# Two-layer transformer with attention, convolution, dense FFN, pooling and mixture of experts

A Trainium2 kernel in raw Bass, and a series of changes to it. Each change is traced through the code, then its result is given.

Weights stream into a ring of seven SBUF slots and are handled in pieces of 1024 columns: the scalar engine writes a float32r high part, the vector engine the remainder, and the tensor engine sums three products per tile in PSUM tensors `Y` and `G`. Each expert pass of the mixture-of-experts loop has 21 chunks and 84 pieces, with the high and low rings running four pieces ahead of the matmuls. The tokens of a pass are gathered by a one-hot matmul and split into `xg_hi` and `xg_lo` during the pass before, or ahead of the loop for the first; the pass runs the gate, up and down projections, and its result is scattered back into `tok` during the following pass, while the last result is added to `h` behind the loop. Eight passes always run, and eight more run when an expert holds over 128 tokens. Ordering between engines comes from explicit counting semaphores such as `pe_piece`, `hi_done`, `lo_done`, `xhi_done`, `xlo_done` and `scat_add`.

## The inputs

The reference program's inputs, by name, type and shape:

~~~text
x: float32 [1, 256, 1024]
p: float32 [2, 1, 256, 256]
norm_mix: float32 [2, 1024]
norm_ffn: float32 [2, 1024]
w_in: float32 [1, 1024, 1792]
q_norm: float32 [1, 64]
k_norm: float32 [1, 64]
conv_w: float32 [1, 31, 512]
conv_b: float32 [1, 512]
conv_ln_g: float32 [1, 512]
conv_ln_b: float32 [1, 512]
w_out: float32 [1, 1024, 1024]
ffn_wg: float32 [1, 1024, 2816]
ffn_wu: float32 [1, 1024, 2816]
ffn_wd: float32 [1, 2816, 1024]
pool_w: float32 [1, 4, 256, 256]
pool_scale: float32 [1, 1024]
router_w: float32 [1, 1024, 8]
moe_wg: float32 [1, 8, 1024, 3584]
moe_wu: float32 [1, 8, 1024, 3584]
moe_wd: float32 [1, 8, 3584, 1024]
ple_norm: float32 [2, 1024]
ple_gate_w: float32 [2, 1024, 1024]
ple_proj: float32 [2, 256, 1024]
~~~

## The kernel

This version passes the check below. Parts that the changes do not touch are left out, as marked.

~~~python
import concourse.bass as bass
import numpy as np
from concourse import mybir
F32 = mybir.dt.float32
F32R = mybir.dt.float32r
I32 = mybir.dt.int32
U32 = mybir.dt.uint32
ALU = mybir.AluOpType
ACT = mybir.ActivationFunctionType
AX = mybir.AxisListType
P = 128
D = 1024
SEQ = 256
T = SEQ // P
KT = D // P
GRID_W = 64
HEADS, KV_HEADS, HEAD_DIM = 8, 2, 64
HALF = HEAD_DIM // 2
QK = (HEADS + KV_HEADS) * HEAD_DIM
CONV_CH, CONV_W = 512, 31
CT = CONV_CH // P
PAD = CONV_W // 2
POOL_WINDOWS = (2, 4, 8, 16)
FFN = 2816
NE, EF = 8, 3584
PLE = 256
EPS = 1e-6
COLS = 512
ROWS = 4
PIECE = 1024
CHUNK = 4 * PIECE
RING = 7
AHEAD = 4
FREE_AFTER = 4
NOWHERE = -1000.0
C_IDENT, C_IOTA, C_MEAN, C_ONES, C_BEFORE, C_COS, C_SIN, C_END = 0, 128, 256, 384, 512, 640, 704, 768
V_GAINS, V_CONV_W = 0, 6 * KT
V_CONV_B = V_CONV_W + CT * CONV_W
V_LN_G, V_LN_B, V_ROUTER = V_CONV_B + CT, V_CONV_B + 2 * CT, V_CONV_B + 3 * CT
V_END = V_ROUTER + KT * NE
# ... lines 41 to 52 left out
    return out
def expert_chunks():
    groups = EF // COLS
    out = []
    for j in range(groups + 1):
        if j < groups:
            out += [("moe_wg", j), ("moe_wu", j)]
        if j >= 1:
            out.append(("moe_wd", j - 1))
    return out
DENSE = dense_chunks()
EXPERT = expert_chunks()
TAIL_GATE = (2, 4, 2)
RAW = (1, 2, 4, 5)
SCALED = (0, 3)
EARLY = 20
DIAGS = 6
ND, NX = len(DENSE), len(EXPERT)
GROUPS = EF // COLS
XP = 4 * NX
ITERS = 2 * NE
FIRST = [sum(c[3] for c in DENSE[:n]) for n in range(ND + 1)]
PB = FIRST[ND]
PT = PB + ITERS * XP
assert NX % RING == 0 and XP % AHEAD == 0
def slot_of(n):
    return n if n < FREE_AFTER else n - FREE_AFTER if n < 2 * FREE_AFTER else (n - FREE_AFTER) % RING
def fills_of(n):
    return sum(slot_of(m) == slot_of(n) for m in range(n + 1))
def last_piece_before(n):
    before = [m for m in range(n) if slot_of(m) == slot_of(n)]
    return FIRST[before[-1] + 1] if before else None
XSLOT = [slot_of(ND + i) for i in range(NX)]
XFILL = [sum(slot_of(m) == XSLOT[i] for m in range(ND)) + 1 + sum(XSLOT[q] == XSLOT[i] for q in range(i))
         for i in range(NX)]
PER = NX // RING
def kernel_program(nc, a, out):
    def sb(name, shape, dt=F32):
        return nc.alloc_sbuf_tensor(name, shape, dt)
    def sem(name):
        return nc.alloc_semaphore(name)
# ... lines 94 to 100 left out
    h = sb("h", [P, T, D])
    tok = sb("tok", [P, T, D])
    misc = sb("misc", [P, 2304])
    cst = sb("cst", [P, C_END])
# ... lines 105 to 130 left out
    def carve(n):
        taken[0] += n
        assert taken[0] <= (RING - FREE_AFTER) * CHUNK
        return scratch[:, taken[0] - n:taken[0]]
# ... lines 135 to 153 left out
    def diag_of(c, k):
        return (diag_early if k < EARLY else diag_late)[:, (c - 2) * DIAGS + k % DIAGS, :]
    def diag_used(k):
        return k - DIAGS + 1 if k < EARLY or k >= EARLY + DIAGS else 0
# ... lines 158 to 163 left out
    def p_views(mT):
        return [mT[:, 0:2, :].rearrange("p k (t n) -> p k t n", t=T),
                mT[:, :, P:SEQ].rearrange("p (k b) n -> p k b n", k=2)[:, :, 2:4, :]]
# ... lines 167 to 174 left out
    Y = nc.alloc_psum_tensor("Y", [P, 4, 512], F32)
    G = nc.alloc_psum_tensor("G", [P, 4, 512], F32)
# ... lines 177 to 228 left out
    def moe_source(name, j, e):
        w = a[name][0]
        if name == "moe_wd":
            return w[bass.ds(e, 1), j * COLS:(j + 1) * COLS, :].rearrange("o (r p) n -> p (o r) n", p=P), ROWS, D
        return w[bass.ds(e, 1), :, j * COLS:(j + 1) * COLS].rearrange("o (k p) n -> p (o k) n", p=P), KT, COLS
    def piece_at(buf, n, width):
        return buf[:, n % AHEAD, :].rearrange("p (r n) -> p r n", n=width)
# ... lines 236 to 238 left out
    def _(sp):
        def load(n_slot, src, rows, width):
            dst = ring[:, n_slot, 0:rows * width].rearrange("p (r n) -> p r n", r=rows)
            sp.dma_start(dst, src).then_inc(slot_in[n_slot], 16)
        for t in range(T):
            sp.dma_start(h[:, t, :], a["x"][0, t * P:(t + 1) * P, :]).then_inc(x_in[t], 16)
        for n, chunk in enumerate(DENSE):
# ... lines 246 to 250 left out
            load(slot_of(n), *dense_source(*chunk))
        def expert_loads(first, last, base):
            with sp.Fori(first, last) as it:
                for i, (name, j) in enumerate(EXPERT):
                    before = PB + 4 * (i - RING + 1) if i >= RING else FIRST[ND - RING + i + 1]
                    sp.wait_ge(lo_done, it * XP + before)
                    load(XSLOT[i], *moe_source(name, j, it - base))
        def tail_load(m):
            k0 = sum(TAIL_GATE[:m])
            off = 2 * PIECE if m == 0 else 0
            dst = ring[:, XSLOT[m], off:off + TAIL_GATE[m] * PIECE].rearrange("p (r n) -> p r n", n=D)
            ins = sp.dma_start(dst, a["ple_gate_w"][1, k0 * P:(k0 + TAIL_GATE[m]) * P, :].rearrange("(r p) n -> p r n", p=P))
            if m:
                ins.then_inc(slot_in[XSLOT[m]], 16)
                return
            ins.then_inc(tail_in, 16)
            sp.wait_ge(tail_in, 16)
            load(XSLOT[0], a["ple_proj"][1].rearrange("(r p) n -> p r n", p=P), 2, D)
# ... lines 269 to 291 left out
    def _(act):
        small = [(cst[:, :], a["consts"]), (vec[:, :], a["vectors"]),
                 (qk_gain, a["qk_gain"].broadcast_to([P, QK]))]
        for dst, src in small:
            act.dma_start(dst, src).then_inc(small_in, 16)
        n_small = 16 * 3
        def hi(n, chunk_sem=None, value=None, where=None):
            if chunk_sem is not None:
                act.wait_ge(chunk_sem, value)
            act.activation(hi_ring[:, n % AHEAD, :], where, ACT.Copy).then_inc(hi_done, 1)
        did = [0]
        def hi_upto(last):
            while did[0] <= min(last, PB - 1):
                n = did[0]
                c = max(m for m in range(ND) if FIRST[m] <= n)
                s = slot_of(c)
                if n >= AHEAD:
                    act.wait_ge(pe_piece, n - AHEAD + 1)
                off = (n - FIRST[c]) * PIECE
                hi(n, slot_in[s], 16 * fills_of(c), ring[:, s, off:off + PIECE])
                did[0] += 1
            for q in range(max(did[0] - PB, 0), last - PB + 1):
                act.wait_ge(pe_piece, PB + q - AHEAD + 1)
                hi(PB + q, slot_in[XSLOT[0]], 16 * XFILL[0], ring[:, XSLOT[0], q * PIECE:(q + 1) * PIECE])
                did[0] += 1
        def norm(i):
            act.activation(std[:, i, 0:1], eps[:, 0:1], ACT.Sqrt).then_inc(warm, 1)
            act.wait_ge(warm, i + 1)
            for t in range(T):
                act.wait_ge(h_ready, T * i + t + 1) if i else act.wait_ge(x_in[t], 16)
                act.activation(tok[:, t, :], h[:, t, :], ACT.Square, accum_out=ss[:, i, t:t + 1]).then_inc(ss_done, 1)
                act.wait_ge(ss_done, T * i + t + 1)
                act.activation(std[:, i, t:t + 1], ss[:, i, t:t + 1], ACT.Sqrt, bias=eps[:, 0:1], scale=1.0 / D).then_inc(std_done, 1)
        def norm_hi(i, bank=G8):
            for k in range(KT):
                act.wait_ge(tr_done, KT * i + (k | 1) + 1)
                act.activation(xT_hi[:, k, :], bank[:, k, :], ACT.Copy, scale=gains[:, i, k:k + 1]).then_inc(nhi_done, 1)
# ... lines 329 to 335 left out
        act.activation(sig_b, G8[:, 4:8, :], ACT.Sigmoid).then_inc(sig_done, 1)
        def diagonals(first, last):
            for k in range(first, min(last, CONV_W)):
                if diag_used(k) > 0:
                    act.wait_ge(conv_mm_a, diag_used(k))
                act.activation(diag_of(3, k), ident, ACT.Copy, scale=conv_w[:, 3, k:k + 1]).then_inc(diag_a, 1)
# ... lines 342 to 356 left out
        for i in range(HEADS + 2):
# ... lines 358 to 364 left out
            if 1 <= i <= HEADS:
                act.wait_ge(pt_done, i)
                act.activation(probT[:, (i - 1) % 2, :, :],
                               Y[:, 2 + (i - 1) % 2, :].rearrange("p (k n) -> p k n", k=2), ACT.Copy).then_inc(pt_copied, 1)
            if i >= 3 and i % 2 == 1:
                c = (i - 3) // 2
                act.wait_ge(o_done, c + 1)
# ... lines 372 to 394 left out
        def p_high(i):
            act.wait_ge(ptok_tr, i + 1)
            act.activation(pT_hi[i], p_bank[i].rearrange("p k (t n) -> p k t n", t=T), ACT.Copy).then_inc(p_hi, 1)
# ... lines 398 to 417 left out
        def gate(i, norm_i, gate_end):
            act.wait_ge(rstd_done, T * (norm_i + 1))
            for b in range(2 * T):
                if b < 2 * T - 1:
                    act.wait_ge(bank_done, 3 * (2 + i) + b + 1)
                else:
                    act.wait_ge(pe_piece, gate_end)
                act.activation(tok[:, b // 2, (b % 2) * 512:(b % 2 + 1) * 512], Y[:, b, :], ACT.Sigmoid,
                               scale=rstd[:, norm_i, b // 2:b // 2 + 1]).then_inc(sig_gate, 1)
        g0 = [n for n in range(ND) if DENSE[n][0] == "proj0"][0]
# ... lines 428 to 430 left out
        norm(2)
        hi_upto(FIRST[g0 + 3] - 3 + AHEAD)
        gate(0, 2, FIRST[g0 + 3])
        norm(3)
        hi_upto(FIRST[g0 + 3] - 1 + AHEAD)
        act.activation(rw_hi[:, :, :], rw, ACT.Copy).then_inc(rw_hi_done, 1)
        norm_hi(3)
        act.wait_ge(tr_done, 4 * KT)
        act.dma_start(scale_row, a["pool_scale"][0:1, :].broadcast_to([P, D])).then_inc(scale_in, 16)
        hi_upto(PB - 2 + AHEAD)
        norm_hi(4)
        norm(4)
        hi_upto(PB - 1 + AHEAD)
        act.wait_ge(route_v, 1)
        act.activation(rt[:, 48:50], rt[:, 46:48], ACT.Exp).then_inc(gap_exp, 1)
        def gathered_hi(value, first=0, last=KT):
            act.wait_ge(gath_mm, value)
            for k in range(first, last):
                src = (G[:, 3, :], Y[:, 2, :])[k // 4][:, (k % 4) * P:(k % 4 + 1) * P]
                act.activation(xg_hi[:, k, :], src, ACT.Copy, scale=gains[:, 4, k:k + 1]).then_inc(xhi_done, 1)
        gathered_hi(1)
        def experts(first, last):
            with act.Fori(first, last) as it:
                for q in range(XP):
                    n = q + AHEAD
                    c, nxt = (n // 4) % NX, n // XP
                    act.wait_ge(pe_piece, it * XP + (PB + q + 1))
                    if n % 4 == 0:
                        act.wait_ge(slot_in[XSLOT[c]], it * (16 * PER) + 16 * (XFILL[c] + PER * nxt))
                    hi(PB + n, None, None, ring[:, XSLOT[c], (n % 4) * PIECE:(n % 4 + 1) * PIECE])
                    name, j = EXPERT[q // 4]
                    s = q % 4
                    if name == "moe_wg" and s == 3:
                        if j >= 1:
                            act.wait_ge(at_mm, it * GROUPS + j)
                            act.activation(aT_hi[:, (j - 1) % 2, :, :], G[:, 2, :].rearrange("p (f n) -> p f n", f=4),
                                           ACT.Copy).then_inc(at_hi, 1)
                        act.wait_ge(pe_piece, it * XP + (PB + q + 1))
                        act.activation(x_act, G[:, 0, :], ACT.Silu).then_inc(xsilu, 1)
                    if name == "moe_wu" and s == 3 and j == 3:
                        act.wait_ge(sp_mm, it + 1)
                        act.activation(spread, Y[:, 3, 0:SEQ], ACT.Copy).then_inc(sp_out, 1)
                    if name == "moe_wd" and j == GROUPS - 2:
                        gathered_hi(it + 2, 2 * s, 2 * s + 2)
                    if name == "moe_wd" and s == 2 and j == GROUPS - 2:
                        act.wait_ge(at_mm, it * GROUPS + GROUPS)
                        act.activation(aT_hi[:, (GROUPS - 1) % 2, :, :], G[:, 2, :].rearrange("p (f n) -> p f n", f=4),
                                       ACT.Copy).then_inc(at_hi, 1)
                    if name == "moe_wd" and s == 3 and j == GROUPS - 1:
                        act.wait_ge(pe_piece, it * XP + (PB + q + 1))
                        act.activation(y_sb, Y[:, 0:2, :].rearrange("p b n -> p (b n)"), ACT.Copy).then_inc(y_out, 1)
        experts(0, NE)
        act.wait_ge(tabs_done, 1)
        n_most = act.value_load(most[0:1, 0:1])
        with act.If(n_most > P):
            experts(NE, ITERS)
        with act.Else():
            for s, base, per in ((hi_done, PB + AHEAD, XP), (y_out, 1, 1), (sp_out, 1, 1)):
                act.wait_ge(s, base + NE * per)
                act.sem_inc(s, NE * per)
            act.nop()
        tdid = [AHEAD]
        def tail_upto(last):
            while tdid[0] <= last:
                q = tdid[0]
                c = q // 4
                act.wait_ge(pe_piece, PT + q - AHEAD + 1)
                if q % 4 == 0:
                    act.wait_ge(slot_in[XSLOT[c]], 16 * (XFILL[c] + PER * ITERS))
                hi(PT + q, None, None, ring[:, XSLOT[c], (q % 4) * PIECE:(q % 4 + 1) * PIECE])
                tdid[0] += 1
# ... lines 502 to 508 left out
    def _(dve):
        chain = [0]
        def link(ins):
            chain[0] += 1
            ins.then_inc(chain_v, 1)
            dve.wait_ge(chain_v, chain[0])
        def lo(n, where):
            dve.tensor_tensor(lo_ring[:, n % AHEAD, :], where, hi_ring[:, n % AHEAD, :].bitcast(F32),
                              ALU.subtract).then_inc(lo_done, 1)
        did = [0]
        def lo_upto(last):
            while did[0] <= last:
                n = did[0]
                dve.wait_ge(hi_done, n + 1)
                if n < PB:
                    c = max(m for m in range(ND) if FIRST[m] <= n)
                    off = (n - FIRST[c]) * PIECE
                    lo(n, ring[:, slot_of(c), off:off + PIECE])
                else:
                    lo(n, ring[:, XSLOT[0], (n - PB) * PIECE:(n - PB + 1) * PIECE])
                did[0] += 1
        def factor(i, t):
            dve.wait_ge(std_done, T * i + t + 1)
            dve.reciprocal(rstd[:, i, t:t + 1], std[:, i, t:t + 1]).then_inc(rstd_done, 1)
        def norm(i):
            for t in range(T):
                factor(i, t)
                dve.wait_ge(rstd_done, T * i + t + 1)
                dve.tensor_scalar(tok[:, t, :], h[:, t, :], rstd[:, i, t:t + 1], None, ALU.mult).then_inc(tok_done, 1)
        def norm_lo(i, bank=G8):
            for k in range(KT):
                dve.wait_ge(nhi_done, KT * i + (k | 1) + 1)
                dve.scalar_tensor_tensor(out=xT_lo[:, k, :], in0=bank[:, k, :], scalar=gains[:, i, k:k + 1],
                                         in1=xT_hi[:, k, :].bitcast(F32), op0=ALU.mult, op1=ALU.subtract).then_inc(nlo_done, 1)
        def add_rows(i, use=None, end=None):
            for t in range(T):
                if use is not None:
                    dve.wait_ge(bank_done, 3 * use + 2) if t == 0 else dve.wait_ge(pe_piece, end)
                dve.tensor_tensor(h[:, t, :], h[:, t, :], Y[:, 2 * t:2 * t + 2, :].rearrange("p b n -> p (b n)"),
                                  ALU.add).then_inc(h_ready, 1)
            dve.wait_ge(h_ready, T * (i + 1))
        dve.memset(eps[:, :], EPS).then_inc(eps_set, 1)
# ... lines 551 to 560 left out
        def tap(n):
            k, c = taps[n]
            if k == 0:
                dve.tensor_scalar(conv[:, c, :], upad[:, c, 0:SEQ], conv_w[:, c, 0:1], conv_b[:, c:c + 1],
                                  ALU.mult, ALU.add).then_inc(conv_v, 1)
            else:
                dve.wait_ge(conv_v, n - 1)
                dve.scalar_tensor_tensor(out=conv[:, c, :], in0=upad[:, c, k:k + SEQ], scalar=conv_w[:, c, k:k + 1],
                                         in1=conv[:, c, :], op0=ALU.mult, op1=ALU.add).then_inc(conv_v, 1)
        nt = 0
        for n in range(8, 14):
# ... lines 572 to 577 left out
        link(dve.tensor_tensor(sq, qk, qk, ALU.mult))
        dve.tensor_reduce(s_small[:, 0:20], sq.rearrange("p t (n f) -> p (t n) f", f=HEAD_DIM), AX.X, ALU.add).then_inc(qk_ss, 1)
        dve.wait_ge(qk_std, 1)
        link(dve.reciprocal(s_small[:, 0:20], s_small[:, 20:40]))
# ... lines 582 to 647 left out
        def p_low(i):
            dve.wait_ge(p_hi, i + 1)
            dve.tensor_tensor(pT_lo[i], p_bank[i].rearrange("p k (t n) -> p k t n", t=T), pT_hi[i].bitcast(F32),
                              ALU.subtract).then_inc(p_lo, 1)
        last_group = max(c[2] for c in DENSE if c[0] == "ffn_wg")
        for n in range(6, ND):
# ... lines 654 to 678 left out
        for t in range(T):
            dve.wait_ge(bank_done, 3 * 1 + 2) if t == 0 else dve.wait_ge(pe_piece, FIRST[g0])
            dve.scalar_tensor_tensor(out=h[:, t, :], in0=Y[:, 2 * t:2 * t + 2, :].rearrange("p b n -> p (b n)"),
                                     scalar=rstd[:, 1, t:t + 1], in1=h[:, t, :], op0=ALU.mult, op1=ALU.add).then_inc(h_ready, 1)
        dve.wait_ge(h_ready, T * 3)
        def gate(i):
            for b in range(2 * T):
                t, c = b // 2, slice((b % 2) * 512, (b % 2 + 1) * 512)
                dve.wait_ge(sig_gate, 2 * T * i + b + 1)
                link(dve.tensor_tensor(tok[:, t, c], tok[:, t, c], G[:, b, :], ALU.mult))
                ins = dve.tensor_tensor(h[:, t, c], h[:, t, c], tok[:, t, c], ALU.add)
                if i:
                    ins.then_inc(gated, 1)
                elif b % 2:
                    ins.then_inc(h_ready, 1)
# ... lines 694 to 707 left out
        for s in range(2):
            c = slice(s * 512, (s + 1) * 512)
            dve.wait_ge(pe_piece, PB - 1 + s)
            for t in range(T):
                dve.tensor_tensor(tok[:, t, c], Y[:, 2 * t + s, :], scale_row[:, c], ALU.mult).then_inc(scaled, 1)
            for t in range(T):
                dve.wait_ge(scaled, T * s + t + 1)
                dve.tensor_tensor(h[:, t, c], h[:, t, c], tok[:, t, c], ALU.add).then_inc(h_ready if s else pooled, 1)
        norm_lo(4)
        for t in range(T):
# ... lines 718 to 745 left out
        link(ins)
        dve.tensor_tensor(mask, hot1, hot2, ALU.add).then_inc(mask_done, 1)
        dve.wait_ge(gap_exp, 1)
        link(dve.tensor_scalar(one_more, ex, 1.0, None, ALU.add))
        link(dve.reciprocal(p1, one_more))
        link(dve.tensor_tensor(p2, p1, ex, ALU.mult))
# ... lines 752 to 754 left out
        for t in range(T):
            ins = dve.scalar_tensor_tensor(out=gate_a[:, t, :], in0=hot2[:, t, :], scalar=p2[:, t:t + 1], in1=gate_a[:, t, :],
                                           op0=ALU.mult, op1=ALU.add)
        link(ins)
        for s in range(2):
            dve.tensor_copy(gate_tab[:, :, s * NE:(s + 1) * NE], gate_a)
        dve.memset(gate_tab[:, :, ITERS:], 0.0)
        dve.memset(slot_tab[:, :, ITERS:], NOWHERE)
        dve.wait_ge(mask_done, 1)
        dve.wait_ge(rank_mm, 1)
        ranks = Y[:, 1, 0:16].rearrange("p (t e) -> p t e", t=T)
        link(dve.scalar_tensor_tensor(out=rank1, in0=ranks, scalar=-NOWHERE, in1=mask, op0=ALU.add, op1=ALU.mult))
        for s in range(2):
            dve.tensor_scalar(slot_tab[:, :, s * NE:(s + 1) * NE], rank1, NOWHERE - s * P, None, ALU.add)
        link(dve.tensor_reduce(top_count, Y[:, 2, 0:8], AX.X, ALU.max))
        link(dve.tensor_copy(most[:, :], top_count))
        dve.sem_inc(tabs_done, 1)
        def gathered_lo(value, first=0, last=KT):
            for k in range(first, last):
                dve.wait_ge(xhi_done, value + (k | 3) + 1)
                src = (G[:, 3, :], Y[:, 2, :])[k // 4][:, (k % 4) * P:(k % 4 + 1) * P]
                dve.scalar_tensor_tensor(out=xg_lo[:, k, :], in0=src, scalar=gains[:, 4, k:k + 1],
                                         in1=xg_hi[:, k, :].bitcast(F32), op0=ALU.mult, op1=ALU.subtract).then_inc(xlo_done, 1)
        def picks(it):
            for t in range(T):
                slot = slot_tab[:, t, bass.ds(it, 1)]
                dve.tensor_scalar(pick[:, t, :], iota, slot, rstd[:, 4, t:t + 1], ALU.is_equal, ALU.mult).then_inc(pick_done, 1)
                dve.tensor_scalar(pick_gated[:, t, :], iota, slot, gate_tab[:, t, bass.ds(it, 1)], ALU.is_equal, ALU.mult).then_inc(pick_done, 1)
        picks(0)
        lo_upto(PB - 1 + AHEAD)
        gathered_lo(0)
        def experts(first, last):
            with dve.Fori(first, last) as it:
                for q in range(XP):
                    n = q + AHEAD
                    c = (n // 4) % NX
                    dve.wait_ge(hi_done, it * XP + (PB + n + 1))
                    lo(PB + n, ring[:, XSLOT[c], (n % 4) * PIECE:(n % 4 + 1) * PIECE])
                    name, j = EXPERT[q // 4]
                    s = q % 4
                    def at_low(j):
                        dve.wait_ge(at_hi, it * GROUPS + (j + 1))
                        dve.tensor_tensor(aT_lo[:, j % 2, :, :], G[:, 2, :].rearrange("p (f n) -> p f n", f=4),
                                          aT_hi[:, j % 2, :, :].bitcast(F32), ALU.subtract).then_inc(at_lo, 1)
                    if name == "moe_wg" and s == 3:
                        if j >= 1:
                            at_low(j - 1)
                        else:
                            dve.wait_ge(scat_mm, it + 1)
                            dve.wait_ge(scat_add, it * 4 + 1)
                    u = q - 3
                    if 0 <= u < 4:
                        acc = tok[:, u // 2, (u % 2) * 512:(u % 2 + 1) * 512]
                        dve.tensor_tensor(acc, acc, (G[:, 3, :], Y[:, 2, :], Y[:, 3, :], G[:, 2, :])[u], ALU.add).then_inc(scat_add, 1)
                    if name == "moe_wu" and s == 0 and j == 5:
                        dve.wait_ge(sp_mm, it + 1)
                        picks(it + 1)
                    if name == "moe_wu" and s == 3:
                        dve.wait_ge(pe_piece, it * XP + (PB + q + 1))
                        dve.wait_ge(xsilu, it * GROUPS + (j + 1))
                        dve.tensor_tensor(x_act, x_act, G[:, 1, :], ALU.mult).then_inc(xmul, 1)
                    if name == "moe_wd" and s == 2 and j == GROUPS - 2:
                        at_low(GROUPS - 1)
                    if name == "moe_wd" and j >= GROUPS - 2:
                        at = {GROUPS - 2: (0, 0, 1, 2, 4), GROUPS - 1: (4, 5, 6, 7, 8)}[j]
                        if at[s + 1] > at[s]:
                            gathered_lo(it * KT + KT, at[s], at[s + 1])
        experts(0, NE)
        dve.wait_ge(tabs_done, 1)
        n_most = dve.value_load(most[0:1, 0:1])
        with dve.If(n_most > P):
            experts(NE, ITERS)
        with dve.Else():
            for s, base, per in ((lo_done, PB + AHEAD, XP), (xlo_done, KT, KT), (scat_add, 1, 4)):
                dve.wait_ge(s, base + NE * per)
                dve.sem_inc(s, NE * per)
            dve.nop()
        dve.wait_ge(scat_add, 4 * ITERS + 1)
        for t in range(T):
            ins = dve.tensor_tensor(h[:, t, :], h[:, t, :], tok[:, t, :], ALU.add)
        link(ins)
        dve.wait_ge(last_mm, 1)
        add_rows(5)
        tdid = [AHEAD]
        def tail_upto(last):
            while tdid[0] <= last:
                q = tdid[0]
                dve.wait_ge(hi_done, PT + q + 1)
                lo(PT + q, ring[:, XSLOT[q // 4], (q % 4) * PIECE:(q % 4 + 1) * PIECE])
                tdid[0] += 1
# ... lines 845 to 852 left out
    def _(pool):
# ... lines 854 to 856 left out
        for k in range(CONV_W):
            if k == EARLY:
                pool.wait_ge(qk_tr, 1)
            if diag_used(k) > 0:
# ... lines 861 to 864 left out
        pool.memset(spread, 0.0).then_inc(sp_out, 1)
        pool.memset(tok[:, :, :], 0.0).then_inc(scat_add, 1)
    @block.tensor
    def _(pe):
        def piece(n, last):
            last.then_inc(pe_piece, 1)
        def three(dst, s_hi, s_lo, m_hi, m_lo, start, stop):
            pe.matmul(dst, s_hi, m_hi, start=start, stop=False, skip_group_check=True)
            pe.matmul(dst, s_lo, m_hi, start=False, stop=False, skip_group_check=True)
            return pe.matmul(dst, s_hi, m_lo, start=False, stop=stop, skip_group_check=True)
        def norm(i, bank=G8):
            src = h if i in RAW else tok
            for half in range(2):
                for t in range(T):
                    if i == 4 and half == 0:
                        pe.wait_ge(pooled, t + 1)
                    elif i in RAW:
                        pe.wait_ge(h_ready, T * i + t + 1)
                    else:
                        pe.wait_ge(tok_done, T * SCALED.index(i) + t + 1)
                    for k in range(half * KT // 2, (half + 1) * KT // 2):
                        ins = pe.transpose(bank[:, k, t * P:(t + 1) * P], src[:, t, k * P:(k + 1) * P], ident)
                        if t == T - 1:
                            ins.then_inc(tr_done, 1)
        def cols_tokens(n0, pieces, dst, width):
            per = PIECE // width
            for s in range(pieces):
                pe.wait_ge(lo_done, n0 + s + 1)
                w_hi, w_lo = piece_at(hi_ring, n0 + s, width), piece_at(lo_ring, n0 + s, width)
                for r in range(per):
                    k = s * per + r
                    for t in range(T):
                        ins = three(dst(t), xT_hi[:, k, t * P:(t + 1) * P], xT_lo[:, k, t * P:(t + 1) * P],
                                    w_hi[:, r, :], w_lo[:, r, :], k == 0, k == KT - 1)
                piece(n0 + s, ins)
            return ins
        def cols_channels(n0, pieces, bank0, width, i):
# ... lines 902 to 914 left out
            return ins
        def rows(n, s_hi, s_lo, bank, first, last):
            pe.wait_ge(lo_done, n + 1)
            w_hi, w_lo = hi_ring[:, n % AHEAD, :], lo_ring[:, n % AHEAD, :]
            if len(s_hi.shape) == 2:
                s_hi, s_lo = (s.rearrange("p (t n) -> p t n", t=T) for s in (s_hi, s_lo))
            for t in range(T):
                for c in range(2):
                    ins = three(bank[:, 2 * t + c, :], s_hi[:, t, :], s_lo[:, t, :],
                                w_hi[:, c * 512:(c + 1) * 512], w_lo[:, c * 512:(c + 1) * 512], first, last)
            piece(n, ins)
            return ins
# ... lines 927 to 944 left out
        cols_tokens(12, 2, lambda t: Y[:, 2 + t, 0:256], 256)
        def conv_taps(first, last):
            for k in range(first, min(last, CONV_W)):
                for c, made, done in ((2, diag_p, conv_mm_p), (3, diag_a, conv_mm_a)):
                    pe.wait_ge(made, k + 1)
                    pe.matmul(G[:, c, 0:SEQ], diag_of(c, k), upad[:, c, k:k + SEQ],
                              start=(k == 0), stop=(k == CONV_W - 1)).then_inc(done, 1)
# ... lines 952 to 961 left out
        for i in range(HEADS + 2):
            if i < HEADS:
# ... lines 964 to 966 left out
                for t in range(T):
                    ins = pe.matmul(Y[:, i % 2, t * SEQ:(t + 1) * SEQ], qT[lo_p:lo_p + HEAD_DIM, i // 2, t * P:(t + 1) * P],
                                    kT[lo_p:lo_p + HEAD_DIM, i // 4, :], start=True, stop=True)
                ins.then_inc(sc_done, 1)
            conv_taps(EARLY + 2 * i, EARLY + 2 * i + 2)
            if 1 <= i <= HEADS:
                hd = i - 1
# ... lines 974 to 981 left out
            if i >= 2:
                hd = i - 2
                pe.wait_ge(pt_copied, hd + 1)
                if hd >= 4 and hd % 2 == 0:
                    pe.wait_ge(o_lo, hd // 2 - 1)
                lo_p = (hd % 2) * HEAD_DIM
# ... lines 988 to 998 left out
        ins.then_inc(mean_mm, 1)
        rows(14, mT_hi[:, 0, :], mT_lo[:, 0, :], Y, True, False)
        pe.wait_ge(sq_done, 1)
        for c in range(CT):
# ... lines 1003 to 1011 left out
        def p_transposes(i):
            pe.wait_ge(p_in, 16 * 2 * T)
            for k in range(2):
                for t in range(T):
                    ins = pe.transpose(p_bank[i][:, k, t * P:(t + 1) * P], p_tok[i][t][:, k * P:(k + 1) * P], ident)
            ins.then_inc(ptok_tr, 1)
        last_group = max(c[2] for c in DENSE if c[0] == "ffn_wg")
        norm(1, Y8)
        for n in range(6, ND):
            name, _, j, pieces = DENSE[n]
            if name == "ffn_wg":
# ... lines 1023 to 1025 left out
                if j == 0:
                    pe.wait_ge(factor_d, T)
                    for t in range(T):
                        ins = pe.matmul(Y[:, 0, t * P:(t + 1) * P], ones_mat, factor_diag[:, t, :], start=True, stop=True)
                    ins.then_inc(factor_mm, 1)
            if name == "ffn_wu":
                if j >= 1:
                    pe.wait_ge(fmul, j)
                cols_channels(FIRST[n], pieces, 2, COLS * pieces // 4, 1)
            if name == "ffn_wd":
                if j == last_group:
                    for i in range(2):
                        p_transposes(i)
                pe.wait_ge(factor_out, 1)
                pe.wait_ge(flo, j + 1)
                if j == last_group:
                    b = 4 * (j % 2)
                    last_rows(FIRST[n], [(mT_hi[:, b + f, :], mT_lo[:, b + f, :]) for f in range(2)], Y)
                    continue
                for f in range(pieces):
                    b = 4 * (j % 2) + f
                    rows(FIRST[n] + f, mT_hi[:, b, :], mT_lo[:, b, :], Y, j == 0 and f == 0, False)
        def ple(i, norm_i, first):
            pe.wait_ge(p_lo, 2)
            rows(first, pT_hi[i][:, 0], pT_lo[i][:, 0], G, True, False)
            norm(norm_i, Y8)
            rows(first + 1, pT_hi[i][:, 1], pT_lo[i][:, 1], G, False, True)
            pe.wait_ge(nlo_done, KT * (norm_i + 1))
            for k in range(KT - 2):
                rows(first + 2 + k, xT_hi[:, k, :], xT_lo[:, k, :], Y, k == 0, False)
            last_rows(first + KT, [(xT_hi[:, k, :], xT_lo[:, k, :]) for k in (KT - 2, KT - 1)], Y)
        ple(0, 2, FIRST[[n for n in range(ND) if DENSE[n][0] == "proj0"][0]])
        pe.wait_ge(band_in, 16)
        for t in range(T):
            pe.wait_ge(tok_done, T + t + 1)
            for k in range(KT):
                ins = pe.matmul(G8[:, k, :], tok[:, t, k * P:(k + 1) * P], bands[:, t, k // 2, :],
                                start=(t == 0 and k % 2 == 0), stop=(t == T - 1), skip_group_check=True)
                if t == T - 1:
                    ins.then_inc(tr_done, 1)
        for s in range(2):
            n = FIRST[ND - 1] + s
            pe.wait_ge(lo_done, n + 1)
            w_hi, w_lo = piece_at(hi_ring, n, 256), piece_at(lo_ring, n, 256)
            for r in range(4):
                g, k = 2 * s + r // 2, 4 * s + r
                pe.wait_ge(nlo_done, KT * 3 + k + 1)
                for t in range(T):
                    ins = three(Y[:, 2 * t + g // 2, (g % 2) * 256:(g % 2 + 1) * 256], xT_hi[:, k, t * P:(t + 1) * P],
                                xT_lo[:, k, t * P:(t + 1) * P], w_hi[:, r, :], w_lo[:, r, :], k % 4 == 0, k % 2 == 1)
            piece(n, ins)
        norm(4)
        pe.wait_ge(rw_lo_done, 1)
        pe.wait_ge(h_ready, T * 5)
        for k in range(KT):
            pe.wait_ge(nlo_done, KT * 4 + k + 1)
            for t in range(T):
                ins = three(Y[:, 0, t * NE:(t + 1) * NE], xT_hi[:, k, t * P:(t + 1) * P], xT_lo[:, k, t * P:(t + 1) * P],
                            rw_hi[:, k, :], rw_lo[:, k, :], t == 0 and k == 0, k == KT - 1)
        ins.then_inc(logit_mm, 1)
        pe.wait_ge(mask_done, 1)
        mask = rt[:, 88:104].rearrange("p (t e) -> p t e", t=T)
        pe.matmul(Y[:, 1, 0:NE], before_mat, mask[:, 0, :], start=True, stop=True)
        pe.matmul(Y[:, 1, NE:2 * NE], before_mat, mask[:, 1, :], start=True, stop=False)
        pe.matmul(Y[:, 1, NE:2 * NE], ones_mat, mask[:, 0, :], start=False, stop=True)
        pe.matmul(Y[:, 2, 0:NE], ones_mat, mask[:, 0, :], start=True, stop=False)
        pe.matmul(Y[:, 2, 0:NE], ones_mat, mask[:, 1, :], start=False, stop=True).then_inc(rank_mm, 1)
        def gather():
            for k in range(KT):
                dst = (G[:, 3, :], Y[:, 2, :])[k // 4][:, (k % 4) * P:(k % 4 + 1) * P]
                for t in range(T):
                    ins = pe.matmul(dst, h[:, t, k * P:(k + 1) * P], pick[:, t, :], start=(t == 0), stop=(t == T - 1))
            ins.then_inc(gath_mm, 1)
        def scatter(banks):
            for u, dst in enumerate(banks):
                ins = pe.matmul(dst, spread[:, (u // 2) * P:(u // 2 + 1) * P], y_sb[:, (u % 2) * 512:(u % 2 + 1) * 512],
                                start=True, stop=True)
            return ins
        pe.wait_ge(pick_done, 4)
        pe.wait_ge(tabs_done, 1)
        gather()
        def experts(first, last):
            with pe.Fori(first, last) as it:
                def transposes(j):
                    pe.wait_ge(xmul, it * GROUPS + (j + 1))
                    if j:
                        pe.wait_ge(at_lo, it * GROUPS + j)
                    else:
                        pe.wait_ge(scat_add, it * 4 + 5)
                    for f in range(4):
                        ins = pe.transpose(G[:, 2, f * P:(f + 1) * P], x_act[:, f * P:(f + 1) * P], ident)
                    ins.then_inc(at_mm, 1)
                for i, (name, j) in enumerate(EXPERT):
                    if name == "moe_wd":
                        for f in range(4):
                            if f == 0:
                                pe.wait_ge(at_lo, it * GROUPS + (j + 1))
                            n = PB + 4 * i + f
                            pe.wait_ge(lo_done, it * XP + (n + 1))
                            for c in range(2):
                                ins = three(Y[:, c, :], aT_hi[:, j % 2, f, :], aT_lo[:, j % 2, f, :],
                                            hi_ring[:, n % AHEAD, c * 512:(c + 1) * 512], lo_ring[:, n % AHEAD, c * 512:(c + 1) * 512],
                                            j == 0 and f == 0, j == GROUPS - 1 and f == 3)
                            piece(n, ins)
                            if j == GROUPS - 2 and f == 2:
                                transposes(GROUPS - 1)
                        continue
                    bank, free = (0, xsilu) if name == "moe_wg" else (1, xmul)
                    if j:
                        pe.wait_ge(free, it * GROUPS + j)
                    for s in range(4):
                        n = PB + 4 * i + s
                        pe.wait_ge(lo_done, it * XP + (n + 1))
                        if name == "moe_wg" and j == 0:
                            pe.wait_ge(xlo_done, it * KT + (2 * s + 2))
                        w_hi, w_lo = piece_at(hi_ring, n, 512), piece_at(lo_ring, n, 512)
                        for r in range(2):
                            k = 2 * s + r
                            ins = three(G[:, bank, :], xg_hi[:, k, :], xg_lo[:, k, :], w_hi[:, r, :], w_lo[:, r, :],
                                        k == 0, k == KT - 1)
                        piece(n, ins)
                    if name == "moe_wg":
                        if j == 0:
                            pe.wait_ge(y_out, it + 1)
                            pe.wait_ge(sp_out, it + 1)
                            scatter((G[:, 3, :], Y[:, 2, :], Y[:, 3, :], G[:, 2, :])).then_inc(scat_mm, 1)
                        else:
                            transposes(j - 1)
                    elif j == 3:
                        pe.wait_ge(pick_done, it * 4 + 4)
                        pe.wait_ge(scat_add, it * 4 + 5)
                        for t in range(T):
                            ins = pe.transpose(Y[:, 3, t * P:(t + 1) * P], pick_gated[:, t, :], ident)
                        ins.then_inc(sp_mm, 1)
                    elif j == GROUPS - 1:
                        pe.wait_ge(pick_done, it * 4 + 8)
                        gather()
# ... lines 1163 to 1166 left out
        with pe.Else():
            pe.wait_ge(pe_piece, PB + NE * XP)
            pe.sem_inc(pe_piece, NE * XP)
            pe.nop()
        pe.wait_ge(xlo_done, ITERS * KT + KT)
        pe.wait_ge(y_out, ITERS + 1)
        pe.wait_ge(sp_out, ITERS + 1)
        pe.wait_ge(scat_add, 4 * ITERS + 1)
        scatter([Y[:, b, :] for b in range(4)]).then_inc(last_mm, 1)
        ple(1, 5, PT)
    block.__exit__(None, None, None)
def host_constants():
# ... lines 1179 to 1190 left out
    bands = np.zeros((4, SEQ, SEQ), np.float32)
    for g, w in enumerate(POOL_WINDOWS):
        lo = np.clip(pos - w // 2, 0, SEQ - 1)
        hi = np.clip(pos + w - 1 - w // 2, 0, SEQ - 1)
# ... lines 1195 to 1199 left out
def vectors(v):
    def along(x):
        return x.reshape(-1, P).T
    parts = [along(v[n][i]) for i in range(2) for n in ("norm_mix", "norm_ffn", "ple_norm")]
    parts.append(v["conv_w"][0].reshape(CONV_W, CT, P).transpose(2, 1, 0).reshape(P, -1))
    parts += [along(v[n][0]) for n in ("conv_b", "conv_ln_g", "conv_ln_b")]
    parts.append(v["router_w"][0].reshape(KT, P, NE).transpose(1, 0, 2).reshape(P, -1))
    return np.ascontiguousarray(np.concatenate(parts, axis=1))
_INS = ["x", "p", "w_in", "w_out", "ffn_wg", "ffn_wu", "ffn_wd", "pool_w", "pool_scale", "moe_wg", "moe_wu", "moe_wd",
        "ple_gate_w", "ple_proj"]
def kernel(**inputs):
# ... lines 1211 to 1219 left out
    a = {n[3:]: nc.dram_tensor(n, x.shape, mybir.dt.from_np(x.dtype), kind="ExternalInput").ap() for n, x in arrays.items()}
    out = nc.dram_tensor("out_0", (1, SEQ, D), F32, kind="ExternalOutput").ap()
# ... lines 1222 to 1225 left out
~~~

## The check

Each version is built for the chip and then run in the instruction-level simulator with its race detector on. The run must end, and the outputs must be finite and agree with the reference within bounds. A version can fail by a data race (a PSUM bank conflict among them), a semaphore race, a deadlock, NaN or inf, wrong values, a read of memory that it has not written, or a refusal by the build. The simulator fills memory that was never written with NaN and refuses most reads of bytes that still belong to an earlier tile.

## Change 1, to the kernel above

~~~diff
--- before.py
+++ after.py
@@ -65,7 +65,7 @@
 TAIL_GATE = (2, 4, 2)
 RAW = (1, 2, 4, 5)
 SCALED = (0, 3)
-EARLY = 20
+EARLY = 16
 DIAGS = 6
 ND, NX = len(DENSE), len(EXPERT)
 GROUPS = EF // COLS
@@ -443,9 +443,9 @@
         hi_upto(PB - 1 + AHEAD)
         act.wait_ge(route_v, 1)
         act.activation(rt[:, 48:50], rt[:, 46:48], ACT.Exp).then_inc(gap_exp, 1)
-        def gathered_hi(value, first=0, last=KT):
+        def gathered_hi(value):
             act.wait_ge(gath_mm, value)
-            for k in range(first, last):
+            for k in range(KT):
                 src = (G[:, 3, :], Y[:, 2, :])[k // 4][:, (k % 4) * P:(k % 4 + 1) * P]
                 act.activation(xg_hi[:, k, :], src, ACT.Copy, scale=gains[:, 4, k:k + 1]).then_inc(xhi_done, 1)
         gathered_hi(1)
@@ -470,8 +470,8 @@
                     if name == "moe_wu" and s == 3 and j == 3:
                         act.wait_ge(sp_mm, it + 1)
                         act.activation(spread, Y[:, 3, 0:SEQ], ACT.Copy).then_inc(sp_out, 1)
-                    if name == "moe_wd" and j == GROUPS - 2:
-                        gathered_hi(it + 2, 2 * s, 2 * s + 2)
+                    if name == "moe_wu" and s == 3 and j == GROUPS - 1:
+                        gathered_hi(it + 2)
                     if name == "moe_wd" and s == 2 and j == GROUPS - 2:
                         act.wait_ge(at_mm, it * GROUPS + GROUPS)
                         act.activation(aT_hi[:, (GROUPS - 1) % 2, :, :], G[:, 2, :].rearrange("p (f n) -> p f n", f=4),
@@ -769,8 +769,8 @@
         link(dve.tensor_reduce(top_count, Y[:, 2, 0:8], AX.X, ALU.max))
         link(dve.tensor_copy(most[:, :], top_count))
         dve.sem_inc(tabs_done, 1)
-        def gathered_lo(value, first=0, last=KT):
-            for k in range(first, last):
+        def gathered_lo(value):
+            for k in range(KT):
                 dve.wait_ge(xhi_done, value + (k | 3) + 1)
                 src = (G[:, 3, :], Y[:, 2, :])[k // 4][:, (k % 4) * P:(k % 4 + 1) * P]
                 dve.scalar_tensor_tensor(out=xg_lo[:, k, :], in0=src, scalar=gains[:, 4, k:k + 1],
@@ -802,10 +802,9 @@
                         else:
                             dve.wait_ge(scat_mm, it + 1)
                             dve.wait_ge(scat_add, it * 4 + 1)
-                    u = q - 3
-                    if 0 <= u < 4:
-                        acc = tok[:, u // 2, (u % 2) * 512:(u % 2 + 1) * 512]
-                        dve.tensor_tensor(acc, acc, (G[:, 3, :], Y[:, 2, :], Y[:, 3, :], G[:, 2, :])[u], ALU.add).then_inc(scat_add, 1)
+                            for u, src in enumerate((G[:, 3, :], Y[:, 2, :], Y[:, 3, :], G[:, 2, :])):
+                                acc = tok[:, u // 2, (u % 2) * 512:(u % 2 + 1) * 512]
+                                dve.tensor_tensor(acc, acc, src, ALU.add).then_inc(scat_add, 1)
                     if name == "moe_wu" and s == 0 and j == 5:
                         dve.wait_ge(sp_mm, it + 1)
                         picks(it + 1)
@@ -813,12 +812,10 @@
                         dve.wait_ge(pe_piece, it * XP + (PB + q + 1))
                         dve.wait_ge(xsilu, it * GROUPS + (j + 1))
                         dve.tensor_tensor(x_act, x_act, G[:, 1, :], ALU.mult).then_inc(xmul, 1)
+                        if j == GROUPS - 1:
+                            gathered_lo(it * KT + KT)
                     if name == "moe_wd" and s == 2 and j == GROUPS - 2:
                         at_low(GROUPS - 1)
-                    if name == "moe_wd" and j >= GROUPS - 2:
-                        at = {GROUPS - 2: (0, 0, 1, 2, 4), GROUPS - 1: (4, 5, 6, 7, 8)}[j]
-                        if at[s + 1] > at[s]:
-                            gathered_lo(it * KT + KT, at[s], at[s + 1])
         experts(0, NE)
         dve.wait_ge(tabs_done, 1)
         n_most = dve.value_load(most[0:1, 0:1])
@@ -1046,7 +1043,7 @@
                     b = 4 * (j % 2) + f
                     rows(FIRST[n] + f, mT_hi[:, b, :], mT_lo[:, b, :], Y, j == 0 and f == 0, False)
         def ple(i, norm_i, first):
-            pe.wait_ge(p_lo, 2)
+            pe.wait_ge(p_lo, i + 1)
             rows(first, pT_hi[i][:, 0], pT_lo[i][:, 0], G, True, False)
             norm(norm_i, Y8)
             rows(first + 1, pT_hi[i][:, 1], pT_lo[i][:, 1], G, False, True)
@@ -1060,7 +1057,7 @@
             pe.wait_ge(tok_done, T + t + 1)
             for k in range(KT):
                 ins = pe.matmul(G8[:, k, :], tok[:, t, k * P:(k + 1) * P], bands[:, t, k // 2, :],
-                                start=(t == 0 and k % 2 == 0), stop=(t == T - 1), skip_group_check=True)
+                                start=(t == 0 and k % 2 == 0), stop=(t == T - 1))
                 if t == T - 1:
                     ins.then_inc(tr_done, 1)
         for s in range(2):
@@ -1133,11 +1130,11 @@
                     bank, free = (0, xsilu) if name == "moe_wg" else (1, xmul)
                     if j:
                         pe.wait_ge(free, it * GROUPS + j)
+                    if name == "moe_wg" and j == 0:
+                        pe.wait_ge(xlo_done, it * KT + KT)
                     for s in range(4):
                         n = PB + 4 * i + s
                         pe.wait_ge(lo_done, it * XP + (n + 1))
-                        if name == "moe_wg" and j == 0:
-                            pe.wait_ge(xlo_done, it * KT + (2 * s + 2))
                         w_hi, w_lo = piece_at(hi_ring, n, 512), piece_at(lo_ring, n, 512)
                         for r in range(2):
                             k = 2 * s + r
~~~

The change lowers EARLY, lets gathered_hi, gathered_lo and the four tok adds each run in one go, merges the xlo_done waits, makes ple wait for p_lo at i + 1, and drops skip_group_check from the bands matmuls. Two things are to be checked: whether both p_bank views are fully read before ple writes G, and whether the bands matmuls' start and stop flags satisfy the group check.

`p_transposes` writes each `p_bank[i]` as 2 by 256 fp32 columns, one 2048-byte bank. `Y` and `G` fill all eight banks, and `Y` holds the running ffn_wd sum at that time, so both views lie in `G`. The scalar engine reads them in `p_high(0)` and `p_high(1)`; `p_low(i)` waits for `p_hi` at i + 1, reads the same bank and raises `p_lo`.

`ple(0, ...)` now runs `pe.wait_ge(p_lo, i + 1)`, a count of 1, which `p_low(0)` alone supplies. Then `rows(first, pT_hi[i][:, 0], pT_lo[i][:, 0], G, True, False)` writes `bank[:, 2 * t + c, :]`, all four banks of `G`. Its own wait, on `lo_done`, counts weight pieces, and the `hi` of that piece asks `pe_piece` for a count reached ahead of `p_transposes`, so it need not follow `p_high(1)`. The read in `p_high(1)` is left unordered against a tensor write to its bank. The Trainium skill, page "PSUM — Partial Sum Buffer", makes that a collision.

In the bands matmuls even k carries `start=True` at t == 0, odd k never does, and all stop at t == 1. They stand after `ple(0, ...)` in the tensor queue, so a run meets the conflict on `G` before it reaches them.

Verdict: it fails with a data race.

Result: the version failed with a data race.

~~~text
PsumBankConflict: PSUM bank conflict (core 0): PE WRITE(G) and the earlier Activation READ(G) both use PSUM bank 7, partitions 0-31, and nothing orders them: the earlier instruction is Activation instruction #216 and engine PE is only synchronized with Activation instructions through #215. Two engines may not access one 2048-byte PSUM bank within the same 32-partition quadrant at the same time, reads included and whether or not their bytes overlap (here partitions 0-127 on Activation and 0-127 on PE): the bank is one single-ported RAM per partition and the hardware does not arbitrate. On trn2 the NEFF runs to completion and NRT reports TRAINIUM_NC_ERROR_TYPE_PSUM_COLLISION (NRT_EXEC_COMPLETED_WITH_ERR, code 1004), a colliding read can return corrupted data and a colliding Activation or DVE write is mostly dropped; measured for every pairing of a PE write, an Activation read or write and a DVE read or write in one block, clean across quadrants and across banks. Order the two with a semaphore wait, or put them on different banks. (neuron-cc's scheduler fences such pairs, in a pass concourse does not run; Tile serializes the accesses to each PSUM bank.)
[cut]
~~~

## Change 2, to the kernel above

This one passes the check and is taken as given; later changes start from it.

~~~diff
--- before.py
+++ after.py
@@ -65,7 +65,7 @@
 TAIL_GATE = (2, 4, 2)
 RAW = (1, 2, 4, 5)
 SCALED = (0, 3)
-EARLY = 20
+EARLY = 16
 DIAGS = 6
 ND, NX = len(DENSE), len(EXPERT)
 GROUPS = EF // COLS
@@ -443,9 +443,9 @@
         hi_upto(PB - 1 + AHEAD)
         act.wait_ge(route_v, 1)
         act.activation(rt[:, 48:50], rt[:, 46:48], ACT.Exp).then_inc(gap_exp, 1)
-        def gathered_hi(value, first=0, last=KT):
+        def gathered_hi(value):
             act.wait_ge(gath_mm, value)
-            for k in range(first, last):
+            for k in range(KT):
                 src = (G[:, 3, :], Y[:, 2, :])[k // 4][:, (k % 4) * P:(k % 4 + 1) * P]
                 act.activation(xg_hi[:, k, :], src, ACT.Copy, scale=gains[:, 4, k:k + 1]).then_inc(xhi_done, 1)
         gathered_hi(1)
@@ -470,8 +470,8 @@
                     if name == "moe_wu" and s == 3 and j == 3:
                         act.wait_ge(sp_mm, it + 1)
                         act.activation(spread, Y[:, 3, 0:SEQ], ACT.Copy).then_inc(sp_out, 1)
-                    if name == "moe_wd" and j == GROUPS - 2:
-                        gathered_hi(it + 2, 2 * s, 2 * s + 2)
+                    if name == "moe_wu" and s == 3 and j == GROUPS - 1:
+                        gathered_hi(it + 2)
                     if name == "moe_wd" and s == 2 and j == GROUPS - 2:
                         act.wait_ge(at_mm, it * GROUPS + GROUPS)
                         act.activation(aT_hi[:, (GROUPS - 1) % 2, :, :], G[:, 2, :].rearrange("p (f n) -> p f n", f=4),
@@ -769,8 +769,8 @@
         link(dve.tensor_reduce(top_count, Y[:, 2, 0:8], AX.X, ALU.max))
         link(dve.tensor_copy(most[:, :], top_count))
         dve.sem_inc(tabs_done, 1)
-        def gathered_lo(value, first=0, last=KT):
-            for k in range(first, last):
+        def gathered_lo(value):
+            for k in range(KT):
                 dve.wait_ge(xhi_done, value + (k | 3) + 1)
                 src = (G[:, 3, :], Y[:, 2, :])[k // 4][:, (k % 4) * P:(k % 4 + 1) * P]
                 dve.scalar_tensor_tensor(out=xg_lo[:, k, :], in0=src, scalar=gains[:, 4, k:k + 1],
@@ -802,10 +802,9 @@
                         else:
                             dve.wait_ge(scat_mm, it + 1)
                             dve.wait_ge(scat_add, it * 4 + 1)
-                    u = q - 3
-                    if 0 <= u < 4:
-                        acc = tok[:, u // 2, (u % 2) * 512:(u % 2 + 1) * 512]
-                        dve.tensor_tensor(acc, acc, (G[:, 3, :], Y[:, 2, :], Y[:, 3, :], G[:, 2, :])[u], ALU.add).then_inc(scat_add, 1)
+                            for u, src in enumerate((G[:, 3, :], Y[:, 2, :], Y[:, 3, :], G[:, 2, :])):
+                                acc = tok[:, u // 2, (u % 2) * 512:(u % 2 + 1) * 512]
+                                dve.tensor_tensor(acc, acc, src, ALU.add).then_inc(scat_add, 1)
                     if name == "moe_wu" and s == 0 and j == 5:
                         dve.wait_ge(sp_mm, it + 1)
                         picks(it + 1)
@@ -813,12 +812,10 @@
                         dve.wait_ge(pe_piece, it * XP + (PB + q + 1))
                         dve.wait_ge(xsilu, it * GROUPS + (j + 1))
                         dve.tensor_tensor(x_act, x_act, G[:, 1, :], ALU.mult).then_inc(xmul, 1)
+                        if j == GROUPS - 1:
+                            gathered_lo(it * KT + KT)
                     if name == "moe_wd" and s == 2 and j == GROUPS - 2:
                         at_low(GROUPS - 1)
-                    if name == "moe_wd" and j >= GROUPS - 2:
-                        at = {GROUPS - 2: (0, 0, 1, 2, 4), GROUPS - 1: (4, 5, 6, 7, 8)}[j]
-                        if at[s + 1] > at[s]:
-                            gathered_lo(it * KT + KT, at[s], at[s + 1])
         experts(0, NE)
         dve.wait_ge(tabs_done, 1)
         n_most = dve.value_load(most[0:1, 0:1])
@@ -1133,6 +1130,8 @@
                     bank, free = (0, xsilu) if name == "moe_wg" else (1, xmul)
                     if j:
                         pe.wait_ge(free, it * GROUPS + j)
+                    if name == "moe_wg" and j == 0:
+                        pe.wait_ge(xlo_done, it * KT + KT)
                     for s in range(4):
                         n = PB + 4 * i + s
                         pe.wait_ge(lo_done, it * XP + (n + 1))
~~~

## Change 3, on top of change 2

~~~diff
--- before.py
+++ after.py
@@ -65,7 +65,7 @@
 TAIL_GATE = (2, 4, 2)
 RAW = (1, 2, 4, 5)
 SCALED = (0, 3)
-EARLY = 16
+EARLY = 20
 DIAGS = 6
 ND, NX = len(DENSE), len(EXPERT)
 GROUPS = EF // COLS
@@ -802,9 +802,10 @@
                         else:
                             dve.wait_ge(scat_mm, it + 1)
                             dve.wait_ge(scat_add, it * 4 + 1)
-                            for u, src in enumerate((G[:, 3, :], Y[:, 2, :], Y[:, 3, :], G[:, 2, :])):
-                                acc = tok[:, u // 2, (u % 2) * 512:(u % 2 + 1) * 512]
-                                dve.tensor_tensor(acc, acc, src, ALU.add).then_inc(scat_add, 1)
+                    u = q - 3
+                    if 0 <= u < 4:
+                        acc = tok[:, u // 2, (u % 2) * 512:(u % 2 + 1) * 512]
+                        dve.tensor_tensor(acc, acc, (G[:, 3, :], Y[:, 2, :], Y[:, 3, :], G[:, 2, :])[u], ALU.add).then_inc(scat_add, 1)
                     if name == "moe_wu" and s == 0 and j == 5:
                         dve.wait_ge(sp_mm, it + 1)
                         picks(it + 1)
@@ -1135,8 +1136,6 @@
                     for s in range(4):
                         n = PB + 4 * i + s
                         pe.wait_ge(lo_done, it * XP + (n + 1))
-                        if name == "moe_wg" and j == 0:
-                            pe.wait_ge(xlo_done, it * KT + (2 * s + 2))
                         w_hi, w_lo = piece_at(hi_ring, n, 512), piece_at(lo_ring, n, 512)
                         for r in range(2):
                             k = 2 * s + r
~~~

The change restores EARLY to 20, spreads the four tok adds over pieces 3 to 6 of each expert, and removes the stepped xlo_done waits. Two things are to be checked: whether each scatter bank in G and Y keeps its contents until its add has raised scat_add, and whether the remaining wait for it * KT + KT covers every xg_hi and xg_lo slice read.

`scatter` fills `G[:, 3, :]`, `Y[:, 2, :]`, `Y[:, 3, :]` and `G[:, 2, :]` behind moe_wg 0. The adds now stand at q = 3, 4, 5 and 6, all behind the `scat_mm` wait at q = 3, and lift `scat_add` from it * 4 + 1 to it * 4 + 5. Meanwhile the tensor engine runs moe_wu 0 and moe_wg 1, which write only banks 0 and 1 of `G`. The next writer of `G[:, 2, :]` is `transposes(0)`, which waits for it * 4 + 5. The `pick_gated` transposes into `Y[:, 3, :]` wait for the same count, and `gather()` stands further down that queue. The add at q = 6 needs n = 10 split, hence piece 6 finished, ahead of that wait, so no circle arises.

`gathered_lo(0)` raises `xlo_done` by 8, and each expert's moe_wu 6 raises it by 8 more. On entry to expert `it` the total is it * 8 + 8, exactly the wait left ahead of the loop, so all eight slices of `xg_lo`, and the `xg_hi` slices each one subtracted, are written. The removed waits asked for 2 to 8 past it * 8, never more.

Verdict: it passes the check.

Result: the version passed the check.

## Change 4, on top of change 2

~~~diff
--- before.py
+++ after.py
@@ -65,7 +65,7 @@
 TAIL_GATE = (2, 4, 2)
 RAW = (1, 2, 4, 5)
 SCALED = (0, 3)
-EARLY = 16
+EARLY = 20
 DIAGS = 6
 ND, NX = len(DENSE), len(EXPERT)
 GROUPS = EF // COLS
@@ -769,8 +769,8 @@
         link(dve.tensor_reduce(top_count, Y[:, 2, 0:8], AX.X, ALU.max))
         link(dve.tensor_copy(most[:, :], top_count))
         dve.sem_inc(tabs_done, 1)
-        def gathered_lo(value):
-            for k in range(KT):
+        def gathered_lo(value, first=0, last=KT):
+            for k in range(first, last):
                 dve.wait_ge(xhi_done, value + (k | 3) + 1)
                 src = (G[:, 3, :], Y[:, 2, :])[k // 4][:, (k % 4) * P:(k % 4 + 1) * P]
                 dve.scalar_tensor_tensor(out=xg_lo[:, k, :], in0=src, scalar=gains[:, 4, k:k + 1],
@@ -1130,8 +1130,6 @@
                     bank, free = (0, xsilu) if name == "moe_wg" else (1, xmul)
                     if j:
                         pe.wait_ge(free, it * GROUPS + j)
-                    if name == "moe_wg" and j == 0:
-                        pe.wait_ge(xlo_done, it * KT + KT)
                     for s in range(4):
                         n = PB + 4 * i + s
                         pe.wait_ge(lo_done, it * XP + (n + 1))
~~~

The change restores EARLY to 20, gives gathered_lo optional first and last arguments, and removes the xlo_done wait ahead of the first moe_wg chunk, leaving the stepped waits. Two things are to be checked: whether the wait for it * KT + (2 * s + 2) covers the xg_hi and xg_lo slices piece s reads, and whether diag_early and diag_late slots are free when diag_of reuses them.

`gathered_lo(0)` and `gathered_lo(it * KT + KT)` pass no bounds, so each covers slices 0 to 7 and raises `xlo_done` once per slice in k order. The total on entry to expert `it` climbs to 8 + 8 * it. Piece s of moe_wg 0 reads slices 2s and 2s + 1, and its wait for it * KT + (2 * s + 2) is met only when slices 0 to 2s + 1 of this round are written. Each low slice had waited for `xhi_done` past its own k, so the `xg_hi` slices are there as well. The pieces write `G[:, 0, :]` alone. At s = 3 the wait is it * 8 + 8, so every read of `G[:, 3, :]` and `Y[:, 2, :]` is over before `scatter` overwrites them.

With `EARLY` at 20, taps 6 to 19 wait for k - 5 finished taps, which frees `diag_early` slot k % 6 from tap k - 6. Taps 20 to 25 take `diag_late` slots 2, 3, 4, 5, 0, 1, none used twice. Taps 26 to 30 wait again for k - 5, so tap k - 6, the slot's user, is finished.

Verdict: it passes the check.

Result: the version passed the check.
